# A change to a kernel

A Trainium2 kernel in raw Bass. Each change is traced through the code before it is run; then its result is given, and at the end why.

## The inputs

From the reference program:

~~~python
D_MODEL = 1024
BATCH = 1
SEQ = 256
DEPTH = 2
CTX_LEN = 256
GRID_W = 64
MLA_HEADS = 4
QK_NOPE = 64
QK_ROPE = 32
V_DIM = 64
Q_LORA = 256
KV_LORA = 128
ATTN_W = MLA_HEADS * V_DIM
Q_BLOCK = 128
ROPE_BASE = 10000.0
AXIS_DIM = QK_ROPE // 2
AXIS_FREQS = AXIS_DIM // 2
CONV_W = 256
CONV_K = 31
FOURIER_W = 256
FOURIER_GROUPS = 4
FOURIER_GDIM = FOURIER_W // FOURIER_GROUPS
SGU_W = 256
SGU_GROUPS = 4
SGU_GDIM = SGU_W // SGU_GROUPS
CHUNK = 128
MIX_W = ATTN_W + CONV_W + FOURIER_W + SGU_W
Q_OFF = 0
KV_OFF = Q_OFF + Q_LORA
ROPE_OFF = KV_OFF + KV_LORA
CONV_OFF = ROPE_OFF + QK_ROPE
FOUR_OFF = CONV_OFF + 2 * CONV_W
SGU_OFF = FOUR_OFF + FOURIER_W
GATE_OFF = SGU_OFF + 2 * SGU_W
IN_DIM = GATE_OFF + MIX_W
RMS_EPS = 1e-6
LN_EPS = 1e-5
N_MIX_HEADS = 16
HEAD_DIM = D_MODEL // N_MIX_HEADS
N_HEADS_DIL = 6
DILATED_PAIRS = ((128, 1), (512, 4), (2048, 16))
N_HEADS_DIFF = 4
DIFF_QK_DIM = HEAD_DIM // 2
N_HEADS_SB = 6
D_IN = sum(IN_SIZES)
D_FF = 2816
NORM_EPS = 1e-6
def setup_inputs(seed=0):
    out = dict(first_inputs(seed))
    for name, value in second_inputs(seed + 1).items():
        if name != "x":
            out[name + "_2"] = value
    return out
def setup_inputs(seed=0):
    import zlib
    import numpy as np
    out = dict(_drawn_inputs(seed))
    spreads = {}
    factors = {'ctx': 4.5,
     'b_ada': 3.865,
     'norm_g': 5.325,
     'q_norm_g': 8.0,
     'kv_norm_g': 8.0,
     'conv_b': 8.0,
     'conv_ln_g': 8.0,
     'conv_ln_b': 35.131,
     'b_pw': 25.939,
     'b_fourier': 23.341,
     'sgu_ln_g': 8.0,
     'sgu_ln_b': 8.0,
     'diff_subln_gain_2': 14.577}
    for name, (base, spread) in spreads.items():
        noise = np.random.default_rng([zlib.crc32(name.encode()), seed]).standard_normal(out[name].shape)
        drawn = base * np.exp(spread * noise) if base else spread * noise
        out[name] = __import__('jax').numpy.asarray(drawn.astype(out[name].dtype))
    for name, factor in factors.items():
        out[name] = (out[name] * factor).astype(out[name].dtype)
    return out
~~~

## The kernel

This version passes the check below. Parts that the changes do not touch are left out, as marked.

~~~python
from contextlib import ExitStack
import numpy as np
import concourse.bass as bass
from concourse import mybir
F32 = mybir.dt.float32
F32R = mybir.dt.float32r
ACT = mybir.ActivationFunctionType
ALU = mybir.AluOpType
AXX = mybir.AxisListType.X
P = 128
D = 1024
KD = D // P
T = 256
TT = 512
# ... lines 15 to 20 left out
CONV_K = 31
PAD = CONV_K // 2
CONV_AHEAD = 22
# ... lines 24 to 37 left out
RING = 3
# ... lines 39 to 42 left out
class Marks:
# ... lines 44 to 46 left out
    def sem(self, stage):
        if stage not in self.sems:
            self.sems[stage] = self.ctx.enter_context(self.nc.semaphore(stage))
        return self.sems[stage]
    def done(self, stage, *key):
        s = self.sem(stage)
        self.counts[stage] = self.counts.get(stage, 0) + 1
        self.table[(stage,) + key] = self.counts[stage]
        return s, 1
    def at(self, stage, *key):
        return self.sem(stage), self.table.get((stage,) + key, 1)
# ... lines 58 to 108 left out
    for L in range(2):
# ... lines 110 to 114 left out
PB = projection_banks()
# ... lines 116 to 140 left out
def program(nc, I, out, table):
    ctx = ExitStack()
    with ctx:
# ... lines 144 to 146 left out
        done, at = M.done, M.at
# ... lines 148 to 151 left out
        ring, ring_low = twins("weight_ring", [P, RING, 2048], "weight_ring_low", [P, RING, 2048])
# ... lines 153 to 169 left out
        SG, SGL = twins("gated", [P, KD, TT], "gated_low", [P, KD, TT], first)
        xn_blocks = SG[:, :, :].rearrange("p a b -> p (a b)").rearrange("p (t d) -> p t d", t=4)
        gate_row, hH = twins("gate_rows", [P, 2, 1024], "hT_high", [P, KD, TT], first)
        hT, hL = twins("hT", [P, KD, TT], "hT_low", [P, KD, TT], first)
        FH = sb("first_high", [P, 2, 1024], first, F32R)
        q_tile, QH = twins("query", [P, 4, 512], "first_high_2", [P, 2, 1024], first)
        SGH = hL
# ... lines 177 to 243 left out
        B = [ctx.enter_context(nc.psum_tensor(f"bank{i}", [P, 512], F32)) for i in range(8)]
# ... lines 245 to 257 left out
        base = {}
# ... lines 259 to 270 left out
        WIN = {}
        for L in range(2):
# ... lines 273 to 315 left out
        for L in range(2):
# ... lines 317 to 323 left out
        def slot(n):
            return ring[:, n % RING, :]
        def filled(n):
            return slot_loaded[n % RING], 16 * (n // RING + 1 + sum(m <= n and m % RING == n % RING for m in two_part))
        def cols(n, w=256):
            return slot(n)[:, 0:8 * w].rearrange("p (k n) -> p k n", k=8)
        def rows(n):
            return slot(n).rearrange("p (r n) -> p r n", r=2)
        def step(v, j, per):
            return v if j is None else j * per + v
        def y_out(i, t, hf):
            return (s_used, unit_base[i + 1]) if (t, hf) == (1, 1) else at("y_ready", "site", i, t, hf)
        def unit_source(U):
            n, half, kind = UNITS2[U]
            return cols(n)[:, :, half * P:(half + 1) * P] if kind == "c" else rows(n)[:, half, :]
        def unit_in(W, U):
            w = W[:, U % SPLIT, :]
            return w.rearrange("p (k n) -> p k n", k=8) if UNITS2[U][2] == "c" else w
# ... lines 342 to 366 stand in the diff
            def fill(n, src, w):
                if n - RING in last_unit:
                    sp.wait_ge(s_low, last_unit[n - RING] + 1)
                elif n >= RING:
                    sp.wait_ge(*at(*LAST[n - RING]))
                if n in two_part:
                    for q in range(2):
                        sp.dma_start(cols(n)[:, :, q * P:(q + 1) * P], src[q]).then_inc(slot_loaded[n % RING], 16)
                    return
                dst = cols(n, w) if w else rows(n)
                sp.dma_start(dst, src).then_inc(slot_loaded[n % RING], 16)
# ... lines 378 to 382 left out
            n_first = base[("ffn", 0)]
# ... lines 384 to 387 left out
            def ffn(idx, last_down):
# ... lines 389 to 396 left out
                with sp.Fori(0, FFN_PAIRS - 2) as j:
                    for q, src in enumerate((g, u, d)):
                        n = b0 + 3 + q
                        sp.wait_ge(s_low, j * 6 + (last_unit[n - RING] + 1))
                        s = src[bass.ds(j + 1, 1)]
                        dst = cols(n) if q < 2 else rows(n)
                        sp.dma_start(dst, s.rearrange("i p a n -> p (i a) n")).then_inc(slot_loaded[n % RING], 16)
# ... lines 404 to 425 left out
        def _(pool):
# ... lines 427 to 447 left out
            def layer(L):
# ... lines 449 to 475 left out
                for t in range(nq // P):
                    for n in range(2):
                        if (t, n) in ADDED[L]:
                            continue
                        pool.wait_ge(*at("out_scaled", "b1", L, t, n))
                        x = xt(t)[:, n * 512:(n + 1) * 512]
                        pool.tensor_tensor(x, x, ytmp[:, n, :], ALU.add).then_inc(*done("x_updated", "b1", L, t, n))
# ... lines 483 to 505 left out
        def _(act):
# ... lines 507 to 515 left out
            act.wait_ge(*at("set_up"))
# ... lines 517 to 527 stand in the diff
                A(SGH[:, b, :], SG[:, b, :], ACT.Copy).then_inc(*done("first_high", "branch", b))
            def gate_copy(L, v, hf):
                act.wait_ge(*at("gate_rows", L, v, hf))
                A(GB[:, v, hf * 512:(hf + 1) * 512], B[GATE_BANK[L][v, hf]][:, :], ACT.Copy).then_inc(*done("gate_row_ready", L, v, hf))
# ... lines 532 to 546 left out
            def second_input(part, pairs):
                for q in pairs:
                    chunks, bank = XT2[part][q]
                    act.wait_ge(*at("x_T", "b1", 1, part, q))
                    act.wait_ge(*at("ada_ready", 1, 1))
                    for n, c in enumerate(chunks):
                        A(hT[:, c, part * T:(part + 1) * T], B[bank][:, n * T:(n + 1) * T], ACT.Identity, scale=adag[:, c, part:part + 1], bias=ada[:, 1, c, part:part + 1]).then_inc(*done("hT_ready_act", "b1", 1, part, c))
            def layer(L):
                nq = TT if L == 0 else T
# ... lines 556 to 558 left out
                    ada_copy(*ADA_START[1])
# ... lines 560 to 572 stand in the diff
                    A(hT[:, c, T:TT], B[XB[L][c]][:, T:TT], ACT.Identity, scale=adag[:, c, 1:2], bias=ada[:, L, c, 1:2]).then_inc(*done("hT_ready_act", "b1", L, c))
                    if L == 0:
                        act.wait_ge(*at("hT_ready_act", "b1", 0, c))
                        A(hH[:, c, :], hT[:, c, :], ACT.Copy).then_inc(*done("first_high", "input", c))
# ... lines 577 to 584 stand in the diff
                        act.wait_ge(*at("conv_tap", L - 1, j, CONV_K - 1))
                    else:
                        act.wait_ge(*at("set_up"))
# ... lines 588 to 620 stand in the diff
                A(rq[:, 1, :], B[5][:, :], ACT.Sqrt, bias=eps[:, 0:1], scale=1.0 / 128).then_inc(*done("kv_root", L))
# ... lines 622 to 663 stand in the diff
                        gate_copy(1, 0, hf)
                for h in range(HEADS):
                    act.wait_ge(*at("q_heads", L, h))
                    act.wait_ge(*at("conv_out", L, 1))
                    A(Q[0:NOPE, h, 0:nq], B[h][0:NOPE, 0:nq], ACT.Copy)
                    if L == 0:
                        A(Q[NOPE:QK, h, T:TT], B[h][NOPE:QK, T:TT], ACT.Copy)
                    A(csg[NOPE:QK, h // 2, (h % 2) * T:(h % 2 + 1) * T], B[h][NOPE:QK, 0:T], ACT.Copy).then_inc(*done("q_copied", L, h))
                if L == 0:
                    ada_copy(*ADA_LATER[0])
                for h in range(HEADS):
                    act.wait_ge(*at("k_heads", L, h))
                    act.wait_ge(*at("fourier_tok", L, 1))
                    A(K[0:NOPE, h, :], B[4 + h % 2][0:NOPE, :], ACT.Copy).then_inc(*done("k_copied", L, h))
                if L == 0:
                    ada_copy(*ADA_LATER[1])
                def weights(i):
                    seg, h, par = UNITS[i] + (i % 2,)
                    keys = TT if seg == 0 else T
# ... lines 683 to 685 left out
                def transposed(i):
                    seg, h = UNITS[i]
                    keys = TT if seg == 0 else T
                    for qt in range(2):
                        act.wait_ge(*at("p_T", L, seg, h, qt))
                        A(PT[i % 4][:, 0:keys // P, qt * P:(qt + 1) * P], B[2 + qt if L == 0 else 2][:, 0:keys].rearrange("p (k n) -> p k n", n=P), ACT.Copy).then_inc(*done("pT_ready", L, seg, h, qt))
                UNITS = [(seg, h) for seg in range(nq // T) for h in range(HEADS)]
                weights(0)
                for i in range(len(UNITS)):
                    if i + 1 < len(UNITS):
                        weights(i + 1)
# ... lines 697 to 703 stand in the diff
                        branch_high(2 + 2 * i)
                        branch_high(3 + 2 * i)
# ... lines 706 to 716 stand in the diff
                if U >= SPLIT:
                    act.wait_ge(s_used, step(U - SPLIT + 1, j, 6))
                A(unit_in(WH, U), unit_source(U), ACT.Copy).then_inc(s_high, 1)
# ... lines 720 to 738 left out
            def site_norm(i):
# ... lines 740 to 743 left out
                for c in range(KD):
# ... lines 745 to 748 left out
                    A(HH[:, c, :], B[X_BANK[c]][:, half * T:(half + 1) * T], ACT.Copy, scale=vT[:, 2, R_PRE + 8 * i + c:R_PRE + 8 * i + c + 1]).then_inc(*done("input_high", i, c))
# ... lines 750 to 903 left out
        def _(dve):
            TS, STT, TTn, CP = dve.tensor_scalar, dve.scalar_tensor_tensor, dve.tensor_tensor, dve.tensor_copy
            dve.wait_ge(*at("vec_transposed"))
            CP(vT[:, :, :], B[0][:, 0:384].rearrange("p (b n) -> p b n", b=3)).then_inc(*done("vec_T", 0))
            def scale_rows(site, tiles):
                for t in tiles:
# ... lines 910 to 912 left out
                    if site == ("b1", 1):
                        dve.wait_ge(*(at("y_ready", "b1", 0, 3, 1) if t == 3 else at("wout_used", 0, 3, 0)))
                    TS(XN(t), xt(t), stat[:, 12 + t:13 + t], None, ALU.mult).then_inc(*done("x_scaled", *site, t))
            def biased(m, b0, b1, stage):
                c = 64 * m + 2 * b0
                TTn(ada[:, m, b0:b1, :], B[7][:, c:c + 2 * (b1 - b0)].rearrange("p (b v) -> p b v", v=2), vT[:, m, b0:b1].unsqueeze(2).to_broadcast([P, b1 - b0, 2]), ALU.add).then_inc(*done(stage, m))
            def modulation(L, half):
                ab, lo = "p (a b) v -> p a b v", 4 * half
                if L == 0:
                    dve.wait_ge(*at("ada_T", *ADA_START[1 + 2 * half]))
                elif half == 0:
                    dve.wait_ge(*at("ada_T", 1, 6))
                    biased(0, 16, 24, "gates_biased")
                rows = B[7][:, 64 * L:64 * L + 32].rearrange("p (a b v) -> p a b v", a=2, v=2)[:, :, lo:lo + 4, :]
                bias = vT[:, L, 0:16].rearrange("p (a b) -> p a b", a=2)[:, :, lo:lo + 4].unsqueeze(3).to_broadcast([P, 2, 4, 2])
# ... lines 928 to 936 stand in the diff
            def out_scaled(L, t, hf):
                dve.wait_ge(*at("y_ready", "b1", L, t, hf))
# ... lines 939 to 941 left out
                elif L:
                    dve.wait_ge(*x_half(0, 3, hf))
                TTn(ytmp[:, hf, :], B[YB[L][t, hf]][:, :], GB[:, t // 2, hf * 512:(hf + 1) * 512], ALU.mult).then_inc(*done("out_scaled", "b1", L, t, hf))
                if (t, hf) in ADDED[L]:
                    x = xt(t)[:, hf * 512:(hf + 1) * 512]
                    dve.wait_ge(*at("out_scaled", "b1", L, t, hf))
                    TTn(x, x, ytmp[:, hf, :], ALU.add).then_inc(*done("x_added", L, t, hf))
            def second_input(part, pairs):
                for q in pairs:
                    chunks, bank = XT2[part][q]
                    dve.wait_ge(*at("x_T", "b1", 1, part, q))
                    dve.wait_ge(*at("ada_ready", 1, 1))
                    for n, c in enumerate(chunks):
                        TS(hT[:, c, part * T:(part + 1) * T], B[bank][:, n * T:(n + 1) * T], adag[:, c, part:part + 1], ada[:, 1, c, part:part + 1], ALU.mult, ALU.add).then_inc(*done("hT_ready_dve", "b1", 1, part, c))
            def layer(L):
                nq = TT if L == 0 else T
                nt = nq // P
                if L == 0:
                    scale_rows(("b1", 0), range(4))
                    modulation(0, 0)
# ... lines 962 to 979 stand in the diff
                            dve.wait_ge(*at("hT_ready_act" if q % 2 == 0 else "hT_ready_dve", "b1", 0, q))
                            TTn(hL[:, q, :], hT[:, q, :], hH[:, q, :].bitcast(F32), ALU.subtract).then_inc(*done("first_low", "input", q))
                conv = conv_steps(L)
                def taps(n):
                    for _ in range(n):
# ... lines 985 to 999 stand in the diff
                CP(krot[NOPE:QK, T:TT], B[6][NOPE:QK, T:TT]).then_inc(*done("key_rope", "copied", L))
                TTn(ropet[NOPE:QK, 0:T], B[7][NOPE:QK, 0:T], rsin, ALU.mult).then_inc(*done("key_rope", "sin", L))
# ... lines 1002 to 1015 stand in the diff
                    dve.wait_ge(*at("proj", L, "v", t))
                    dve.bn_stats(stat[:, 44:50], B[PB[L]["v", t]][:, 0:256]).then_inc(*done("v_bn", L, t))
                    CP(VN[:, t, :], B[PB[L]["v", t]][:, 0:256]).then_inc(*done("v_copied", L, t))
# ... lines 1019 to 1028 stand in the diff
                    STT(cacc[:, j, 0:nq], B[4][:, 0:nq], -1.0 / 256, cacc[:, j, 0:nq], ALU.mult, ALU.add).then_inc(*done("conv_centred", L, j))
                dve.wait_ge(*at("q_root", L))
                dve.reciprocal(rq[:, 0, 0:nq], rq[:, 0, 0:nq]).then_inc(*done("inverse", "q", L))
                dve.wait_ge(*at("inverse", "q", L))
# ... lines 1033 to 1040 stand in the diff
                STT(kvp, kvp, vT[:, L, R_KVN:R_KVN + 1], rq[:, 1, :], ALU.mult, ALU.mult).then_inc(*done("kv_latent", L))
                dve.wait_ge(*at("v_root", L))
                dve.reciprocal(stat[:, 40:40 + nt], stat[:, 40:40 + nt]).then_inc(*done("inverse", "v", L))
                dve.wait_ge(*at("inverse", "v", L))
# ... lines 1045 to 1052 stand in the diff
                dve.wait_ge(*at("conv_root", L))
                dve.reciprocal(rq[:, 0, 0:nq], rq[:, 0, 0:nq]).then_inc(*done("inverse", "conv", L))
                dve.wait_ge(*at("inverse", "conv", L))
                for j in range(2):
# ... lines 1057 to 1064 stand in the diff
                    STT(SG[:, 4 + m, 0:nq], B[4 + m][:, 0:nq], vT[:, L, R_BF + m:R_BF + m + 1], SG[:, 4 + m, 0:nq], ALU.add, ALU.mult).then_inc(*done("four_branch", L, m))
# ... lines 1066 to 1068 left out
                for m in range(2):
                    dve.wait_ge(*at("sgu_mixed", L, m))
                    dve.wait_ge(*at("u_gated", L, m))
                    TTn(SG[:, 6 + m, 0:nq], B[4 + m][:, 0:nq], U[:, m, 0:nq], ALU.mult).then_inc(*done("sgu_branch", L, m))
                for j in range(2):
# ... lines 1074 to 1077 left out
                    TTn(qn, qc, rcos.unsqueeze(1).to_broadcast([ROPE, 2, T]), ALU.mult).then_inc(*done("query_rope", "cos", L, j))
# ... lines 1079 to 1081 left out
                    TTn(part, B[j][NOPE:QK, :].rearrange("p (h n) -> p h n", h=2), rsin.unsqueeze(1).to_broadcast([ROPE, 2, T]), ALU.mult).then_inc(*done("query_rope", "sin", L, j))
                    dve.wait_ge(*at("query_rope", "sin", L, j))
                    dve.wait_ge(*at("query_rope", "cos", L, j))
                    TTn(qn, qn, part, ALU.add).then_inc(*done("query_rope", "ready", L, j))
# ... lines 1086 to 1089 left out
                def row_max(i):
                    seg, h, par = UNITS[i] + (i % 2,)
                    for qt in range(2):
                        dve.wait_ge(*at("scores", L, seg, h, qt))
                        dve.reduce_max(stat[:, 16 + 2 * par + qt:17 + 2 * par + qt], B[qt][:, 0:TT if seg == 0 else T], AXX, negate=True).then_inc(*done("neg_max", L, seg, h, qt))
# ... lines 1095 to 1103 left out
                def gated_heads(p):
# ... lines 1105 to 1108 left out
                    TTn(sl, src, sl, ALU.mult).then_inc(*done("attn_ready", L, seg, j))
                row_max(0)
                for i in range(len(UNITS)):
# ... lines 1112 to 1119 left out
                    if L == 0 and i == 5:
# ... lines 1121 to 1134 stand in the diff
                for t in range(nt):
                    for hf in range(2):
                        if (L, t, hf) != (0, 3, 1):
                            out_scaled(L, t, hf)
                        if L == 0 and (t, hf) in ((1, 1), (2, 0)):
                            scale_rows(("b1", 1), [hf ^ 1])
            def conv_steps(L):
                nseg = 2 if L == 0 else 1
                for k in range(CONV_K):
# ... lines 1144 to 1154 left out
            def low(U, j=None):
                dve.wait_ge(s_high, step(turn[U] + 1, j, 6))
                TTn(unit_in(WL, U), unit_source(U), unit_in(WH, U).bitcast(F32), ALU.subtract).then_inc(s_low, 1)
# ... lines 1158 to 1472 left out
        def _(pe):
# ... lines 1474 to 1509 left out
            def three(o, lhs, rhs, start, stop):
                for m, (x, y) in enumerate(((0, 0), (0, 1), (1, 0))):
                    last = mm(o, lhs(x), rhs(y), start=start and m == 0, stop=stop and m == 2, skip_group_check=True)
                return last
# ... lines 1514 to 1520 left out
            def layer(L):
# ... lines 1522 to 1533 left out
                def second_transposes(part, pairs):
                    for q in pairs:
                        chunks, bank = XT2[part][q]
                        for r in hand_over(bank, ("hT_ready_act" if q % 2 == 0 else "hT_ready_dve", "b1", 1, part, chunks[1])):
                            pe.wait_ge(*at(*r))
                    for t in range(2):
                        pe.wait_ge(*at("x_scaled", "b1", 1, 2 * part + t))
                        for q in pairs:
                            chunks, bank = XT2[part][q]
# ... lines 1543 to 1577 left out
                else:
                    for r in hand_over(0):
# ... lines 1580 to 1611 stand in the diff
                    bank = PB[L][name if j is None else key]
                    for r in hand_over(bank, reader):
                        pe.wait_ge(*at(*r))
                    b = B[bank]
                    for k in range(KD):
                        if first:
                            pe.wait_ge(*at("hT_ready_act" if k % 2 == 0 else "hT_ready_dve", "b1", 1, 0, k))
                        if name == "kv":
                            pe.wait_ge(*at("hT_ready_act" if k % 2 == 0 else "hT_ready_dve", "b1", 1, 1, k))
                        last = mm(b[out_rows, 0:ncol], lhs(k), hT[:, k, 0:ncol], start=(k == 0), stop=(k == KD - 1))
                    last.then_inc(*done("proj", L, *key))
                    return last
                def col(n, w, a, m):
                    return lambda k: cols(n, w)[:, k, a:a + m]
# ... lines 1626 to 1638 left out
                def key_rope(n):
# ... lines 1640 to 1649 left out
                    last.then_inc(*done("proj", L, "kr"))
# ... lines 1651 to 1679 left out
                for name, s, rd in (("a", 0, "a_ready"), ("g", 1, "conv_gate_ready"), ("q", 2, "q_part_ready")):
                    n = WIN[L, s]
                    pe.wait_ge(*filled(n))
# ... lines 1683 to 1692 left out
                pe.wait_ge(*filled(n))
# ... lines 1694 to 1698 left out
                for name, s, rd in (("f", 4, "f_ready"), ("u", 5, "u_ready")):
                    n = WIN[L, s]
                    pe.wait_ge(*filled(n))
# ... lines 1702 to 1710 left out
                n = WIN[L, 6]
                pe.wait_ge(*filled(n))
                for t in range(nt):
# ... lines 1714 to 1728 stand in the diff
                    for r in hand_over(6 + t % 2, ("fa_ready", L, t)):
# ... lines 1730 to 1735 left out
                for s in range(4):
                    n = WIN[L, 7 + s]
                    pe.wait_ge(*filled(n))
# ... lines 1739 to 1747 stand in the diff
                                    pe.wait_ge(*at(*r))
                                b = B[6 + m]
                                for sg in range(nq // T):
                                    g = 0
                                    for tl in range(2):
                                        pe.wait_ge(*at("fa_ready", L, 2 * sg + tl))
                                        for cs in range(2):
# ... lines 1755 to 1761 stand in the diff
                                b = B[4 + m]
                                for c in range(2):
# ... lines 1764 to 1770 stand in the diff
                    for r in hand_over(4 + m, ("sgu_branch", L, m)):
# ... lines 1772 to 1829 left out
                def transposes(i, qt):
                    seg, h = UNITS[i]
                    bank = 2 + qt if L == 0 else 2
# ... lines 1833 to 1838 left out
                def weighted(p):
                    seg, j = UNITS[2 * p][0], UNITS[2 * p][1] // 2
                    k0, nk = (0, 4) if seg == 0 else (2, 2)
                    bank, c = (4 + j, 0) if L == 0 else (3, j * T)
# ... lines 1843 to 1847 left out
                    for kt in range(nk):
                        pe.wait_ge(*at("v_heads_ready", L, (k0 + kt) // 2))
                        for q in range(2):
                            h = 2 * j + q
                            last = mm(B[bank][q * 64:(q + 1) * 64, c:c + T], V[:, k0 + kt, h * 64:(h + 1) * 64], PT[(2 * p + q) % 4][:, kt, :], start=(kt == 0), stop=(kt == nk - 1), skip_group_check=True)
                    last.then_inc(*done("attn", L, seg, j))
                def out_banks():
                    for t in range(nt):
                        for hf in range(2):
                            for r in hand_over(YB[L][t, hf], ("out_scaled", "b1", L, t, hf)):
# ... lines 1858 to 1860 left out
                def out_row(s, r):
                    n = base[("wout", L)] + s
                    if r == 0:
                        pe.wait_ge(*filled(n))
# ... lines 1865 to 1873 stand in the diff
                            start = s == 0 and r == 0
                            o, tok, half = B[YB[L][t, hf]][:, :], slice(t * P, (t + 1) * P), slice(hf * 512, (hf + 1) * 512)
                            if L == 0:
                                last = three(o, lambda x: g[x][:, k, tok], lambda y: w[y][:, half], start, final)
                            else:
                                last = mm(o, SG[:, k, tok], rows(n)[:, r, half], start=start, stop=final, skip_group_check=True)
                            if final:
                                last.then_inc(*done("y_ready", "b1", L, t, hf))
                    if not final:
                        last.then_inc(*done("wout_used", L, s, r))
# ... lines 1884 to 2206 left out
    for L in range(2):
# ... lines 2208 to 2218 left out
        I = {n: nc.dram_tensor("in_" + n, v.shape, _mybir.dt.from_np(v.dtype), kind="ExternalInput").ap() for n, v in arrays.items()}
# ... lines 2220 to 2227 left out
~~~

## The check

Each version is built for the chip and then run in the instruction-level simulator with its race detector on. The run must end, and the outputs must be finite and agree with the reference within bounds. A version can fail by a data race, a semaphore race, a deadlock, NaN or inf, wrong values, a read of memory that it has not written, or a refusal by the build. The simulator fills memory that was never written with NaN and refuses most reads of bytes that still belong to an earlier tile.

## Change 1, to the kernel above

~~~diff
--- before.py
+++ after.py
@@ -342,25 +342,25 @@
         def at_slot(m, j=None):
             sem, count = filled(m)
             return sem, step(count, j, 16)
-        FIRST_DONE = [("proj", 0) + e for e in [(n, j) for n in "agq" for j in range(2)] + [("kv",), ("kr",)] + [(n, j) for n in "fu" for j in range(2)] + [("v", 3)] * 2 + [("gate", j) for j in range(8)]]
-        FIRST_DONE += [("wout_used", 0, s, r) for s in range(4) for r in range(2)]
-        def first_slot(u):
-            return WIN[0, u // 2] if u < 22 else base[("wout", 0)] + (u - 22) // 2
-        def first_part(u, ring):
-            w = ring[:, first_slot(u) % RING, :]
+        FIRST_DONE = [[("proj", L) + e for e in [(n, j) for n in "agq" for j in range(2)] + [("kv",), ("kr",)] + [(n, j) for n in "fu" for j in range(2)] + [("v", 3 - 2 * L)] * 2 + [("gate", j) for j in range(8)]] for L in range(2)]
+        FIRST_DONE[0] += [("wout_used", 0, s, r) for s in range(4) for r in range(2)]
+        def first_slot(L, u):
+            return WIN[L, u // 2] if u < 22 else base[("wout", 0)] + (u - 22) // 2
+        def first_part(L, u, ring):
+            w = ring[:, first_slot(L, u) % RING, :]
             if u >= 22:
                 return w[:, (u % 2) * 1024:(u % 2 + 1) * 1024]
             a, m, width = (u % 2 * P, P, 160 if u // 2 == 3 else 256)
             return w[:, 0:8 * width].rearrange("p (k n) -> p k n", k=8)[:, :, a:a + m]
-        def first_raw(u):
-            return first_part(u, ring)
+        def first_raw(L, u):
+            return first_part(L, u, ring)
         def first_high(u):
             w = (FH if u % 4 < 2 else QH)[:, u % 2, :]
             if u >= 22:
                 return w
             return w.rearrange("p (k n) -> p k n", k=KD)
-        def first_low(u):
-            return first_part(u, ring_low)
+        def first_low(L, u):
+            return first_part(L, u, ring_low)
         block = ctx.enter_context(nc.Block())
         @block.sync
         def _(sp):
@@ -517,11 +517,13 @@
             def ada_copy(L, s):
                 act.wait_ge(*at("ada_rows", L, s + 1))
                 A(ada_row[:, ADA_ROW[L, s], :], B[ADA_BANK[L, s]][:, :], ACT.Copy).then_inc(*done("ada_copied", L, s))
-            def split_high(u):
-                act.wait_ge(*filled(first_slot(u)))
-                if u >= 4:
-                    act.wait_ge(*at(*FIRST_DONE[u - 4]))
-                A(first_high(u), first_raw(u), ACT.Copy).then_inc(*done("first_high", "weight", u))
+            def split_high(L, u):
+                act.wait_ge(*filled(first_slot(L, u)))
+                if L and u < 6:
+                    act.wait_ge(*at("y_ready", "b1", 0, 3, 1))
+                elif u >= 4:
+                    act.wait_ge(*at(*FIRST_DONE[L][u - 4]))
+                A(first_high(u), first_raw(L, u), ACT.Copy).then_inc(*done("first_high", "weight", L, u))
             def branch_high(b):
                 for stage in ((("attn_ready", 0, 0, b), ("attn_ready", 0, 1, b)) if b < 2 else ((("conv_branch", "four_branch", "sgu_branch")[b // 2 - 1], 0, b % 2),)):
                     act.wait_ge(*at(*stage))
@@ -560,13 +562,19 @@
                 else:
                     norm(("b1", 1), range(2))
                     second_input(0, (0, 2))
+                    split_high(1, 2)
+                    act.wait_ge(*at("out_scaled", "b1", 0, 3, 1))
+                    for c in range(KD):
+                        act.wait_ge(*at("hT_ready_act" if c % 2 == 0 else "hT_ready_dve", "b1", 1, 0, c))
+                        A(hH[:, c, 0:T], hT[:, c, 0:T], ACT.Copy).then_inc(*done("first_high", "second_input", c))
+                    split_high(1, 3)
                     norm(("b1", 1), range(2, 4))
                 for c in range(0, KD, 2) if L == 0 else ():
                     if c == 4:
                         ada_copy(*ADA_START[2])
                         ada_copy(*ADA_START[3])
-                        split_high(0)
-                        split_high(1)
+                        split_high(0, 0)
+                        split_high(0, 1)
                     act.wait_ge(*at("x_T", "b1", L, c))
                     act.wait_ge(*at("ada_ready", L, c // 4))
                     A(hT[:, c, 0:T], B[XB[L][c]][:, 0:T], ACT.Identity, scale=adag[:, c, 0:1], bias=ada[:, L, c, 0:1])
@@ -577,8 +585,8 @@
                         act.wait_ge(*at("hT_ready_dve", "b1", 0, c + 1))
                         A(hH[:, c + 1, :], hT[:, c + 1, :], ACT.Copy).then_inc(*done("first_high", "input", c + 1))
                 if L == 0:
-                    split_high(2)
-                    split_high(3)
+                    split_high(0, 2)
+                    split_high(0, 3)
                 for j in range(2):
                     act.wait_ge(*at("proj", L, "a", j))
                     if L:
@@ -588,33 +596,30 @@
                     src = B[PB[L]["a", j]][:, 0:nq].rearrange("p (s n) -> p s n", n=T)
                     A(CG[:, j, 0:nq // T, PAD:PAD + T], src, ACT.Copy).then_inc(*done("a_ready", L, j))
                     if L == 0:
-                        split_high(4 + j)
+                        split_high(0, 4 + j)
                 if L:
                     second_input(1, (0, 2))
                 for j in range(2):
                     act.wait_ge(*at("proj", L, "g", j))
                     A(csg[:, j, 0:nq], B[PB[L]["g", j]][:, 0:nq], ACT.Sigmoid).then_inc(*done("conv_gate_ready", L, j))
                     if L == 0 and j == 0:
-                        split_high(6)
+                        split_high(0, 6)
                 if L:
                     ada_copy(*ADA_NEXT[0])
                 for j in range(2):
                     act.wait_ge(*at("proj", L, "q", j))
                     A(qp[:, j, 0:nq], B[PB[L]["q", j]][:, 0:nq], ACT.Copy)
                     A(sq[:, j, 0:nq], B[PB[L]["q", j]][:, 0:nq], ACT.Square).then_inc(*done("q_part_ready", L, j))
-                    if L == 0:
-                        split_high(8 + j)
+                    split_high(L, 8 + j)
                 act.wait_ge(*at("proj", L, "kv"))
                 A(kvp, B[PB[L]["kv"]][:, :], ACT.Copy)
                 A(sq[:, 2, :], B[PB[L]["kv"]][:, :], ACT.Square).then_inc(*done("kv_part_ready", L))
-                if L == 0:
-                    split_high(10)
+                split_high(L, 10)
                 act.wait_ge(*at("proj", L, "kr"))
                 A(kpart, B[PB[L]["kr"]][:, :], ACT.Copy).then_inc(*done("kr_part_ready", L))
-                if L == 0:
-                    split_high(11)
-                else:
+                if L:
                     ada_copy(*ADA_NEXT[1])
+                split_high(L, 11)
                 act.wait_ge(*at("q_square_sum", L))
                 A(rq[:, 0, 0:nq], B[4][:, 0:nq], ACT.Sqrt, bias=eps[:, 2:3], scale=float(QK) / 256).then_inc(*done("q_root", L))
                 act.wait_ge(*at("kv_square_sum", L))
@@ -622,42 +627,40 @@
                 for j in range(2):
                     act.wait_ge(*at("proj", L, "f", j))
                     A(fT[:, j, 0:nq], B[PB[L]["f", j]][:, 0:nq], ACT.Copy).then_inc(*done("f_ready", L, j))
-                    if L == 0:
-                        split_high(12 + j)
+                    split_high(L, 12 + j)
                 act.wait_ge(*at("kr_summed", L))
                 for j in range(2):
                     act.wait_ge(*at("proj", L, "u", j))
                     A(U[:, j, 0:nq], B[PB[L]["u", j]][:, 0:nq], ACT.Copy).then_inc(*done("u_ready", L, j))
-                    if L == 0:
-                        split_high(14 + j)
+                    split_high(L, 14 + j)
                 for t in range(nq // P):
                     act.wait_ge(*at("fourier_feat", L, t))
                     A(FA[:, t, :, :], B[6 + t % 2][:, :].rearrange("p (j n) -> p j n", j=2), ACT.Copy).then_inc(*done("fa_ready", L, t))
-                if L == 0:
-                    split_high(16)
-                    split_high(17)
+                split_high(L, 16)
+                split_high(L, 17)
                 def gate_silu(j):
                     act.wait_ge(*at("proj", L, "gate", j))
                     A(SG[:, j, 0:nq], B[PB[L]["gate", j]][:, 0:nq], ACT.Silu).then_inc(*done("sg_ready", L, j))
-                    if L == 0 and j < 4:
-                        split_high(18 + j)
-                gate_silu(0)
+                    if j < 4:
+                        split_high(L, 18 + j)
+                for j in range(3 if L else 1):
+                    gate_silu(j)
                 for j in range(2):
                     act.wait_ge(*at("conv_centred", L, j))
                     A(sq[:, j, 0:nq], cacc[:, j, 0:nq], ACT.Square).then_inc(*done("conv_square", L, j))
-                gate_silu(1)
-                gate_silu(2)
+                for j in range(3, 5) if L else range(1, 3):
+                    gate_silu(j)
                 act.wait_ge(*at("v_aggr", L, nq // P - 1))
                 A(stat[:, 40:40 + nq // P], stat[:, 33:33 + 2 * (nq // P):2], ACT.Sqrt, bias=eps[:, 1:2]).then_inc(*done("v_root", L))
                 act.wait_ge(*at("conv_var", L))
                 act.wait_ge(*at("q_latent", L, 1))
                 A(rq[:, 0, 0:nq], B[5][:, 0:nq], ACT.Sqrt, bias=eps[:, 1:2], scale=1.0 / 256).then_inc(*done("conv_root", L))
-                gate_silu(3)
-                gate_silu(4)
+                for j in range(5, 7) if L else range(3, 5):
+                    gate_silu(j)
                 for q in range(2):
                     act.wait_ge(*at("conv_normalised", L, q))
                     A(csg[:, q, 0:nq], cacc[:, q, 0:nq], ACT.Silu, scale=vT[:, L, R_CLG + q:R_CLG + q + 1], bias=vT[:, L, R_CLB + q:R_CLB + q + 1]).then_inc(*done("conv_act", L, q))
-                for j in range(5, 8):
+                for j in range(7 if L else 5, 8):
                     gate_silu(j)
                 if L:
                     for hf in range(2):
@@ -697,7 +700,7 @@
                     if L == 0 and i + 2 < len(ADA_LATER):
                         ada_copy(*ADA_LATER[i + 2])
                     if L == 0 and i == 7:
-                        split_high(22)
+                        split_high(0, 22)
                         gate_copy(0, 0, 0)
                     transposed(i)
                     if L == 0 and i < 3:
@@ -706,11 +709,11 @@
                 if L == 0:
                     for v, hf in ((0, 1), (1, 0), (1, 1)):
                         gate_copy(0, v, hf)
-                    split_high(23)
+                    split_high(0, 23)
                     branch_high(0)
                     branch_high(1)
                     for u in range(24, 30):
-                        split_high(u)
+                        split_high(0, u)
                     A(stat[:, 60:61], eps[:, 0:1], ACT.Sqrt)
             def high(U, j=None):
                 act.wait_ge(*at_slot(UNITS2[U][0], j))
@@ -928,9 +931,9 @@
                 TTn(ada[:, L, 0:16, :].rearrange(ab, a=2)[:, :, lo:lo + 4, :], rows, bias, ALU.add).then_inc(*done("ada_biased", L, half))
                 dve.wait_ge(*at("ada_biased", L, half))
                 STT(adag[:, lo:lo + 4, :], ada[:, L, 8 + lo:12 + lo, :], 1.0, vT[:, L, R_NORM + lo:R_NORM + lo + 4].unsqueeze(2).to_broadcast([P, 4, 2]), ALU.add, ALU.mult).then_inc(*done("ada_ready", L, half))
-            def split_low(u):
-                dve.wait_ge(*at("first_high", "weight", u))
-                TTn(first_low(u), first_raw(u), first_high(u).bitcast(F32), ALU.subtract).then_inc(*done("first_low", "weight", u))
+            def split_low(L, u):
+                dve.wait_ge(*at("first_high", "weight", L, u))
+                TTn(first_low(L, u), first_raw(L, u), first_high(u).bitcast(F32), ALU.subtract).then_inc(*done("first_low", "weight", L, u))
             def branch_low(b):
                 dve.wait_ge(*at("first_high", "branch", b))
                 TTn(SGL[:, b, :], SG[:, b, :], SGH[:, b, :].bitcast(F32), ALU.subtract).then_inc(*done("first_low", "branch", b))
@@ -962,18 +965,23 @@
                 else:
                     second_input(0, (1, 3))
                     out_scaled(0, 3, 1)
+                    split_low(1, 2)
+                    for c in range(KD):
+                        dve.wait_ge(*at("first_high", "second_input", c))
+                        TTn(hH[:, c, T:TT], hT[:, c, 0:T], hH[:, c, 0:T].bitcast(F32), ALU.subtract).then_inc(*done("first_low", "second_input", c))
+                    split_low(1, 3)
                     scale_rows(("b1", 1), range(2, 4))
                     second_input(1, (1, 3))
                 for c in range(1, KD, 2) if L == 0 else ():
                     if L == 0 and c == 5:
                         modulation(0, 1)
-                        split_low(0)
+                        split_low(0, 0)
                     dve.wait_ge(*at("ada_ready", L, c // 4))
                     dve.wait_ge(*at("x_T", "b1", L, c))
                     TS(hT[:, c, 0:T], B[XB[L][c]][:, 0:T], adag[:, c, 0:1], ada[:, L, c, 0:1], ALU.mult, ALU.add)
                     TS(hT[:, c, T:TT], B[XB[L][c]][:, T:TT], adag[:, c, 1:2], ada[:, L, c, 1:2], ALU.mult, ALU.add).then_inc(*done("hT_ready_dve", "b1", L, c))
                     if L == 0 and c == 5:
-                        split_low(1)
+                        split_low(0, 1)
                     if L == 0:
                         for q in (c - 1, c):
                             dve.wait_ge(*at("first_high", "input", q))
@@ -985,15 +993,13 @@
                         next(conv, None)
                 if L == 0:
                     for u in range(2, 7):
-                        split_low(u)
-                    for n, u in ((3, 8), (3, 9), (3, 10), (0, 11), (4, 12), (4, 13)):
-                        taps(n)
-                        split_low(u)
-                else:
-                    taps(CONV_AHEAD - 4)
-                    dve.wait_ge(*at("ada_T", 1, 10))
-                    biased(1, 16, 24, "gates_biased")
-                    taps(4)
+                        split_low(0, u)
+                for n, u in ((3, 8), (3, 9), (3, 10), (0, 11), (4, 12), (4, 13)):
+                    taps(n)
+                    if L and u == 12:
+                        dve.wait_ge(*at("ada_T", 1, 10))
+                        biased(1, 16, 24, "gates_biased")
+                    split_low(L, u)
                 dve.wait_ge(M.sem("base_loaded"), 64)
                 dve.wait_ge(*at("kr_summed", L))
                 TTn(krot[NOPE:QK, 0:T], B[6][NOPE:QK, 0:T], rcos, ALU.mult).then_inc(*done("key_rope", "cos", L))
@@ -1002,14 +1008,11 @@
                 dve.wait_ge(*at("key_rope", "cos", L))
                 dve.wait_ge(*at("key_rope", "sin", L))
                 TTn(krot[NOPE:QK, 0:T], krot[NOPE:QK, 0:T], ropet[NOPE:QK, 0:T], ALU.add).then_inc(*done("key_rope", "ready", L))
-                if L == 0:
-                    taps(4)
-                    split_low(14)
-                    taps(3)
-                    split_low(15)
-                    taps(4)
-                else:
-                    taps(CONV_K)
+                taps(4)
+                split_low(L, 14)
+                taps(3)
+                split_low(L, 15)
+                taps(4)
                 dve.wait_ge(*at("ws_transposed", L))
                 CP(wsT, B[5][:, :].rearrange("p (g n) -> p g n", g=4)).then_inc(*done("wsT_ready", L))
                 for t in range(nt):
@@ -1019,10 +1022,9 @@
                     dve.wait_ge(*at("v_bn", L, t))
                     dve.bn_aggr(stat[:, 32 + 2 * t:34 + 2 * t], stat[:, 44:50]).then_inc(*done("v_aggr", L, t))
                     dve.wait_ge(*at("v_aggr", L, t))
-                if L == 0:
-                    taps(CONV_K)
-                    split_low(16)
-                    split_low(17)
+                taps(CONV_K)
+                split_low(L, 16)
+                split_low(L, 17)
                 dve.wait_ge(*at("conv_mean", L))
                 for j in range(2):
                     dve.wait_ge(*at("conv_tap", L, j, CONV_K - 1))
@@ -1033,8 +1035,7 @@
                 for j in range(2):
                     dve.wait_ge(*at("q_part_ready", L, j))
                     STT(qp[:, j, 0:nq], qp[:, j, 0:nq], vT[:, L, R_QN + j:R_QN + j + 1], rq[:, 0, 0:nq], ALU.mult, ALU.mult).then_inc(*done("q_latent", L, j))
-                if L == 0:
-                    split_low(18)
+                split_low(L, 18)
                 dve.wait_ge(*at("kv_root", L))
                 dve.reciprocal(rq[:, 1, :], rq[:, 1, :]).then_inc(*done("inverse", "kv", L))
                 dve.wait_ge(*at("inverse", "kv", L))
@@ -1045,8 +1046,8 @@
                 for t in range(nt):
                     dve.wait_ge(*at("v_copied", L, t))
                     TS(VN[:, t, :], VN[:, t, :], stat[:, 32 + 2 * t:33 + 2 * t], stat[:, 40 + t:41 + t], ALU.subtract, ALU.mult).then_inc(*done("v_normalised", L, t))
-                if L == 0:
-                    split_low(19)
+                for u in range(19, 22 if L else 20):
+                    split_low(L, u)
                 for m in range(2):
                     dve.wait_ge(*at("fourier_tok", L, m))
                     CP(f_mix[:, m, 0:nq], B[6 + m][:, 0:nq]).then_inc(*done("f_mixed", L, m))
@@ -1057,8 +1058,8 @@
                     dve.wait_ge(*at("conv_square", L, j))
                     TTn(cacc[:, j, 0:nq], cacc[:, j, 0:nq], rq[:, 0, 0:nq], ALU.mult).then_inc(*done("conv_normalised", L, j))
                 if L == 0:
-                    split_low(20)
-                    split_low(21)
+                    split_low(0, 20)
+                    split_low(0, 21)
                 for m in range(2):
                     dve.wait_ge(*at("fourier_out", L, m))
                     dve.wait_ge(*at("sg_ready", L, 4 + m))
@@ -1121,14 +1122,14 @@
                         modulation(1, 0)
                         modulation(1, 1)
                 if L == 0:
-                    split_low(22)
+                    split_low(0, 22)
                 gated_heads(len(UNITS) // 2 - 1)
                 if L == 0:
-                    split_low(23)
+                    split_low(0, 23)
                     branch_low(0)
                     branch_low(1)
                     for u in range(24, 30):
-                        split_low(u)
+                        split_low(0, u)
                 if L:
                     for unit in range(EARLY):
                         low(unit)
@@ -1580,32 +1581,34 @@
                         pe.wait_ge(*at(*r))
                     warm(2)
                     second_transposes(0, range(4))
-                hs = (hH, hL)
+                hs = (hH, hL) if L == 0 else (hH[:, :, 0:T], hH[:, :, T:TT])
                 def project_split(name, j, u, reader):
                     key = (name,) if j is None else (name, j)
-                    bank = PB[0][name if j is None else key]
+                    bank = PB[L][name if j is None else key]
                     for r in hand_over(bank, reader):
                         pe.wait_ge(*at(*r))
-                    pe.wait_ge(*at("first_low", "weight", u))
-                    w = (first_high(u), first_low(u))
+                    pe.wait_ge(*at("first_low", "weight", L, u))
+                    w = (first_high(u), first_low(L, u))
                     for k in range(KD):
-                        last = three(B[bank][:, :], lambda x: w[x][:, k, :], lambda y: hs[y][:, k, :], k == 0, k == KD - 1)
-                    last.then_inc(*done("proj", 0, *key))
+                        if L and u == 2:
+                            pe.wait_ge(*at("first_low", "second_input", k))
+                        last = three(B[bank][:, 0:nq], lambda x: w[x][:, k, :], lambda y: hs[y][:, k, :], k == 0, k == KD - 1)
+                    last.then_inc(*done("proj", L, *key))
                 def first_two():
                     for j in range(2):
                         for r in hand_over(PB[0]["a", j], ("a_ready", 0, j)):
                             pe.wait_ge(*at(*r))
-                    w = [(first_high(j), first_low(j)) for j in range(2)]
+                    w = [(first_high(j), first_low(0, j)) for j in range(2)]
                     for k, j in [(k, j) for ks in (range(0, 4), range(4, 6), range(6, 8)) for j in range(2) for k in ks]:
                         if k == 0:
-                            pe.wait_ge(*at("first_low", "weight", j))
+                            pe.wait_ge(*at("first_low", "weight", 0, j))
                         if j == 0:
                             pe.wait_ge(*at("first_low", "input", k))
                         last = three(B[PB[0]["a", j]][:, :], lambda x: w[j][x][:, k, :], lambda y: hs[y][:, k, :], k == 0, k == KD - 1)
                         if k == KD - 1:
                             last.then_inc(*done("proj", 0, "a", j))
                 def project(name, j, n, lhs, out_rows, ncol, reader, first=False):
-                    if L == 0:
+                    if L == 0 or name not in ("a", "q", "kv"):
                         project_split(name, j, {"g": 2, "q": 4, "kv": 6, "f": 8, "u": 10, "gate": 14}[name] + (j or 0), reader)
                         return
                     key = (name,) if j is None else (name, j)
@@ -1714,15 +1717,11 @@
                     for r in hand_over(PB[L]["v", t], ("v_copied", L, t)):
                         pe.wait_ge(*at(*r))
                     b = B[PB[L]["v", t]]
-                    if L == 0:
-                        pe.wait_ge(*at("first_low", "weight", 13))
-                        w = (FH[:, 0:2, :].rearrange("p u (k n) -> p k u n", k=KD), ring_low[:, n % RING, :].rearrange("p (k u n) -> p k u n", k=KD, u=2))
-                        o = b[:, 0:256].rearrange("p (u n) -> p u n", u=2)
+                    pe.wait_ge(*at("first_low", "weight", L, 13))
+                    w = (FH[:, 0:2, :].rearrange("p u (k n) -> p k u n", k=KD), ring_low[:, n % RING, :].rearrange("p (k u n) -> p k u n", k=KD, u=2))
+                    o = b[:, 0:256].rearrange("p (u n) -> p u n", u=2)
                     for k in range(KD):
-                        if L == 0:
-                            last = three(o, lambda x: hs[x][:, k, t * P:(t + 1) * P], lambda y: w[y][:, k], k == 0, k == KD - 1)
-                        else:
-                            last = mm(b[:, 0:256], hT[:, k, t * P:(t + 1) * P], cols(n)[:, k, :], start=(k == 0), stop=(k == KD - 1))
+                        last = three(o, lambda x: hs[x][:, k, t * P:(t + 1) * P], lambda y: w[y][:, k], k == 0, k == KD - 1)
                     last.then_inc(*done("proj", L, "v", t))
                 pe.wait_ge(M.sem("base_loaded"), 64)
                 for t in range(nt):
@@ -1739,9 +1738,9 @@
                     for q in range(2):
                         j = 2 * s + q
                         project("gate", j, n, col(n, 256, q * P, P), allp, nq, ("sg_ready", L, j))
-                        if j == 0:
+                        if j == 2 * L:
                             conv_mean()
-                        if j == 2:
+                        if j == 2 + 2 * L:
                             conv_var()
                             for m in range(2):
                                 for r in hand_over(6 + m, ("f_mixed", L, m)):
@@ -1755,7 +1754,7 @@
                                             last = mm(b[:, sg * T:(sg + 1) * T], FA[:, 2 * sg + tl, m, cs * P:(cs + 1) * P], dft_n[:, cs, tl, :], start=(g == 0), stop=(g == 3))
                                             g += 1
                                 last.then_inc(*done("fourier_tok", L, m))
-                        if j == 4:
+                        if j == 4 + 2 * L:
                             for m in range(2):
                                 for r in hand_over(4 + m, ("four_branch", L, m)):
                                     pe.wait_ge(*at(*r))
@@ -1764,7 +1763,7 @@
                                     pe.wait_ge(*at("f_mixed", L, c))
                                     last = mm(b[:, 0:nq], w_fo[:, c, m * P:(m + 1) * P], f_mix[:, c, 0:nq], start=(c == 0), stop=(c == 1))
                                 last.then_inc(*done("fourier_out", L, m))
-                        if j == 6:
+                        if j == 6 + L:
                             conv_out()
                 pe.wait_ge(*at("wsT_ready", L))
                 for m in range(2):
@@ -1865,9 +1864,9 @@
                     k = 2 * WOUT_ORDER[L][s] + r
                     if L == 0:
                         u = 22 + 2 * s + r
-                        pe.wait_ge(*at("first_low", "weight", u))
+                        pe.wait_ge(*at("first_low", "weight", 0, u))
                         pe.wait_ge(*at("first_low", "branch", k))
-                        g, w = (SGH, SGL), (first_high(u), first_low(u))
+                        g, w = (SGH, SGL), (first_high(u), first_low(0, u))
                     for t in range(nt):
                         for hf in range(2):
                             final = s == 3 and r == 1
~~~

### Trace

1. Hunks in order.
 - FIRST_DONE becomes one list per layer, with `("v", 3 - 2 * L)`; `first_slot`, `first_part`, `first_raw` and `first_low` gain L (ring slots).
 - `split_high(L, u)` gains the `L and u < 6` wait (FH, QH).
 - The layer 1 front on act adds splits 2 and 3 and copies hT[:, c, 0:T] into hH[:, c, 0:T].
 - Act now calls splits 8 to 21 in both layers, and layer 1's gate_silu calls are regrouped as 3, 2, 2, 1.
 - DVE gets `split_low(L, u)`, writes hH[:, c, T:TT] in layer 1, uses one tap schedule for both layers, and moves `biased(1, ...)`.
 - PE: `hs` is per layer; g, f, u, v and gate are split in layer 1; conv_mean, conv_var, fourier_out and conv_out move to j = 2, 4, 6, 7.
 - The wout calls only gain a 0.

2. Piece buffers in layer 1. `first_high` gives FH for u%4 < 2, else QH, at index u%2. The pieces made are 2, 3, 8 to 21.
 - u=2, 3 write QH[0], QH[1] after `("y_ready", "b1", 0, 3, 1)`. Layer 0's last QH users, u=26 and 27, were read by matmuls issued before that one, and the Trainium skill's TensorE page says matmuls start and complete in program order.
 - u=8 (FH[0]) waits FIRST_DONE[1][4], q0. Layer 0's u=28 is already behind the y_ready wait.
 - u=10 (QH[0]) waits kv, which PE issues after g0, the reader of u=2. u=11 waits kr, after g1.
 - u=12 waits f0, u=14 waits u0, u=16 waits v tile 1 (nt is 2), u=18 waits gate 0, u=21 waits gate 3 (u=17).
 Each wait names the buffer's previous reader or a later matmul. DVE's read of the old piece precedes its `first_low` increment, for which that reader waited.

3. Does the ring slot survive the low write? `first_low` and `first_raw` are the same range in `ring_low` and `ring`, whose twin declarations suggest one memory; the body of `twins` is left out. `TTn(first_low(L, u), first_raw(L, u), ...)` is then elementwise over the same indices. The raw `WIN` slots that PE still reads in layer 1 are a, q and kv/kr, that is u=0, 1, 4 to 7, and none is split. DVE's raw read follows `first_high`, which act issued after `filled(...)`. Refill waits on LAST, whose table is left out; a proj mark there still comes after the new matmuls.

4. The second input. Act waits out_scaled (0,3,1), then per c `hT_ready_act` or `hT_ready_dve`, and copies into hH[:, c, 0:T]. DVE waits `("first_high", "second_input", c)` and writes hH[:, c, T:TT] = hT - high. hT stays intact, so the unsplit a, q and kv still read full values. PE waits `("first_low", "second_input", k)` for each k when u == 2, and g is the first reader of the new `hs`; f, u, v and gate follow on the same queue.
 hH is declared with `gate_row`, so does a gate row get trampled? Layer 0's last GB read is out_scaled(0,3,1), awaited before the write. Layer 1's `gate_copy(1, 0, hf)` stands after gate_silu(7), which waited for proj gate 7, the last hH reader. That line closes the aliasing.

5. q_tile is declared with QH. Layer 1 writes Q after gate_silu(7), while the last QH pieces, 18 and 19, are read by gates 4 and 5. No overlap in time.

6. Front of layer 1, deadlock. Act: split 2, eight copies, split 3, norm of tiles 2 and 3. DVE: out_scaled(0,3,1), low 2, eight subtractions, low 3, scale_rows 2 and 3, second_input(1). PE's a needs only hT part 0. The part 1 transposes need x_scaled 2 and 3, and g needs low 2 and 3; neither DVE item waits on g. Whichever side of g the transposes stand (line left out), the chain moves on.

7. Middle of layer 1. DVE: 3 taps, low 8, 3 taps, low 9, 3 taps, low 10, low 11, 4 taps, biased, low 12, 4 taps, low 13. Those are 17 taps; then 4+3+4 give 28, and `taps(CONV_K)` exhausts the generator. The taps need gate outputs from g, whose lows are complete. f0 needs low 8, whose high waits q0; u1 needs low 11, whose high waits kr. v needs low 13, whose high waits f1. DVE reaches kr_summed only after low 13, and act reaches its own kr_summed wait after high 13.
 The moved `("ada_T", 1, 10)` wait now stands ahead of low 12. Would PE issue that transpose only after v? The PE line is left out, so it cannot be closed outright. Act's copy `ADA_NEXT[1]` stands before high 11, so its data does not wait on v.

8. Gates in layer 1, by hand. PE: g0, g1, g2, conv_mean, g3, g4, conv_var and fourier_tok, g5, g6, fourier_out, g7, conv_out.
 - g2 needs low 16; DVE issues lows 16 and 17 before waiting for conv_mean.
 - Act performs silu 0, 1, 2 (highs 18, 19, 20), then conv_square, which needs conv_mean after g2. If bank 4 held gate 2, sg_ready 2 is already issued ahead.
 - silu 3 makes high 21; g4 needs low 18, which DVE issues before its v_root wait. silu 4, then v_root, frees DVE for lows 19, 20, 21.
 - conv_var follows g4 and needs conv_square, already done; conv_root follows silu 4.
 - silu 5 and 6 need lows 19 and 20, ahead of DVE's fourier_tok wait. conv_act precedes silu 7; g7 needs low 21 and follows fourier_out, which needs f_mixed.
 - conv_out after g7 needs conv_act, already issued.
 No cycle appears, and the regrouping 3, 2, 2, 1 matches the moved PE steps. Bank hand-over goes through `hand_over`, called at each use; its body is left out.

9. Operand shapes. Layer 1 split output is `B[bank][:, 0:nq]` = 256 columns against hs[:, k, :] of width 256. The v stationary operand is hs[x][:, k, t*128:(t+1)*128] with t in 0..1, inside 256; the output is 256 columns viewed (2,128) and w[y][:, k] is (2,128). All fit one bank. SBUF is unchanged. The new tensor_tensor inputs are all 128-partition SBUF tiles, so their start quadrants agree.

10. Semaphores and names. `first_high` is incremented only by act, `first_low` only by DVE, and the new keys carry L. The printed wout and first_two waits use 0. key_rope is untouched and piece 7 is never split, so it need not call the changed helpers.

11. Weighing: no race, missing writer or cycle follows from the printed lines. The riskiest new access is hH overlaid on the gate rows, closed by `act.wait_ge(*at("out_scaled", "b1", 0, 3, 1))` and by gate_silu(7) before `gate_copy(1, 0, hf)`. The values should stay close to the reference. The remaining doubt is the unseen place of ada_T and the bank table. The forecast is a pass.

Verdict before the run: it passes the check (chance of passing: 80 in 100).

### Result

The version passed the check. It also gave the right result on a Trainium2 chip.

## Why change 1 passed

A near version failed with a data race:

~~~text
RaceCondition: Single-core race (core 0)
READ(gate_rows) without proper synchronization with prior op WRITE(hT_high) which is DVE instruction #247, but this READ is only synchronized with DVE instructions through #242.
Prior Instruction I-3076 : DVE TensorTensor wait:S[first_high]>=50 out=[dt.float32r@hT_high_set+1792:[[4096, 128], [1, 256]]] in=[dt.float32@hT_set+1536:[[4096, 128], [1, 256]], dt.float32@hT_high_set+1536:[[4096, 128], [1, 256]]] op=AluOpType.subtract  update:S[first_low]++1
[cut]
~~~

From that version to this one:

~~~diff
--- before.py
+++ after.py
@@ -564,4 +564,5 @@
                     second_input(0, (0, 2))
                     split_high(1, 2)
+                    act.wait_ge(*at("out_scaled", "b1", 0, 3, 1))
                     for c in range(KD):
                         act.wait_ge(*at("hT_ready_act" if c % 2 == 0 else "hT_ready_dve", "b1", 1, 0, c))
@@ -964,4 +965,5 @@
                 else:
                     second_input(0, (1, 3))
+                    out_scaled(0, 3, 1)
                     split_low(1, 2)
                     for c in range(KD):
@@ -969,5 +971,4 @@
                         TTn(hH[:, c, T:TT], hT[:, c, 0:T], hH[:, c, 0:T].bitcast(F32), ALU.subtract).then_inc(*done("first_low", "second_input", c))
                     split_low(1, 3)
-                    out_scaled(0, 3, 1)
                     scale_rows(("b1", 1), range(2, 4))
                     second_input(1, (1, 3))
~~~

The easiest place to break is the memory that `gate_row, hH = twins("gate_rows", ..., "hT_high", ...)` gives to both names. Layer 1 now writes hH again: act fills `hH[:, c, 0:T]` and DVE fills `hH[:, c, T:TT]`. Meanwhile layer 0's last gate product, `out_scaled(0, 3, 1)`, still has to read `GB[:, 1, 512:1024]`.

In this version `out_scaled(0, 3, 1)` is issued first. Act waits `at("out_scaled", "b1", 0, 3, 1)` before its first copy, and each DVE subtraction waits for the `first_high` mark of its own chunk's copy, all of which follow that wait. The read is therefore complete before either engine writes.

The near version lacked act's wait and issued `out_scaled(0, 3, 1)` after the subtractions. Its message names a DVE write at hT_high+1792, which is 3*512 + 256, so chunk c = 3. Gate row 1, half 1 covers elements 1536 to 2047, exactly that chunk. The printed part of the message does not name the reader, but the two versions differ only in where `out_scaled(0, 3, 1)` stands and in act's wait for it, so the reader is that product. GB's definition is left out. The wait of 50 agrees: 29 weight, 8 input and 8 branch marks in layer 0, then piece 2, then c = 3 as the fourth copy.

The rule comes from the code and the message: the last read of aliased bytes by another compute instruction must stand before the new writes and be ordered before them, by a semaphore or, on the same engine, by a wait or an explicit drain. A semaphore alone would not have mended the near version, whose product stood behind the subtractions and would have read their results in place of the gate row. The Trainium skill's VectorE page likewise says the DRAIN after every DVE op does not make same-engine read-after-write safe.

The trace in hindsight. The forecast was right. Step 4 decided it: it asked whether the hH write tramples a gate row and closed that with act's wait on `out_scaled`, the line the near version lacked; step 11 named it as the riskiest access.

One clause of step 10 is false: "the new keys carry L" holds for the weight keys, but the new `"second_input"` keys carry no L, which does no harm because only layer 1 makes them. The 17 and 28 taps, the `FIRST_DONE` indices and the gate order all recount.

Step 3 rested on the unseen bodies of `twins` and LAST, step 4 on the unseen definition of GB, step 6 on where the part 1 transposes stand, step 7 on the unseen `ada_T` transpose, and step 8 on `hand_over`. The pass settles the doubts over the `ada_T` order and the bank table for this build in the simulator; the separate chip run gave the right result.

To carry over. When a layer newly reuses a buffer that shares memory under another name, find the last compute read under the other name and check that a semaphore, or on the reader's own engine a wait or an explicit drain, orders it before every new writer other than the reading instruction itself, including writers on the reader's own engine.
